# A change to a kernel

A Trainium2 kernel in raw Bass for eight cores. Each change is traced through the code before it is run; then its result is given, and at the end why.

## The inputs

From the reference program:

~~~python
D_MODEL = 1024
BATCH = 4
SEQ = 4096
DEPTH = 1
CHUNK = 64
Q_BLOCK = 128
HEAD_DIM = 64
ROPE_THETA = 10000.0
EPS = 1e-6
N_DIFF_HEADS = 4
DIFF_V_DIM = 2 * HEAD_DIM
DIFF_QK = N_DIFF_HEADS * 2 * HEAD_DIM
DIFF_V = N_DIFF_HEADS * DIFF_V_DIM
N_FOX_HEADS = 8
FOX_W = N_FOX_HEADS * HEAD_DIM
MIX_W = DIFF_V + FOX_W
PROJ_WIDTHS = (DIFF_QK, DIFF_QK, DIFF_V, FOX_W, FOX_W, FOX_W, N_FOX_HEADS)
D_IN = sum(PROJ_WIDTHS)
N_GROUPS = 4
EXPERTS_PER_GROUP = 4
N_EXPERTS = N_GROUPS * EXPERTS_PER_GROUP
TOP_K_IN_GROUP = 2
D_EXPERT = D_MODEL // 2
def setup_inputs(seed: int = 0) -> dict:
    key = jax.random.key(seed)
    ks = jax.random.split(key, 20)
    f32 = jnp.float32
    nrm = lambda k, shape, s: jax.random.normal(k, shape, f32) * s
    gain = lambda k, shape: 1.0 + 0.02 * jax.random.normal(k, shape, f32)
    return {
        "x": jax.random.normal(ks[0], (BATCH, SEQ, D_MODEL), f32),
        "norm_attn_g": gain(ks[1], (DEPTH, D_MODEL)),
        "w_in": nrm(ks[2], (DEPTH, D_MODEL, D_IN), D_MODEL ** -0.5),
        "b_forget": jax.random.uniform(ks[3], (DEPTH, N_FOX_HEADS), f32, 1.0, 4.0),
        "lambda_q1": nrm(ks[4], (DEPTH, HEAD_DIM), 0.1),
        "lambda_k1": nrm(ks[5], (DEPTH, HEAD_DIM), 0.1),
        "lambda_q2": nrm(ks[6], (DEPTH, HEAD_DIM), 0.1),
        "lambda_k2": nrm(ks[7], (DEPTH, HEAD_DIM), 0.1),
        "diff_norm_g": gain(ks[8], (DEPTH, DIFF_V_DIM)),
        "w_out": nrm(ks[9], (DEPTH, MIX_W, D_MODEL), MIX_W ** -0.5),
        "norm_ffn_g": gain(ks[10], (DEPTH, D_MODEL)),
        "router_group_w": nrm(ks[11], (DEPTH, D_MODEL, N_GROUPS), D_MODEL ** -0.5),
        "router_group_b": nrm(ks[12], (DEPTH, N_GROUPS), 0.01),
        "router_expert_w": nrm(ks[13], (DEPTH, D_MODEL, N_EXPERTS), D_MODEL ** -0.5),
        "router_expert_b": nrm(ks[14], (DEPTH, N_EXPERTS), 0.01),
        "w_gate": nrm(ks[15], (DEPTH, N_EXPERTS, D_MODEL, D_EXPERT), D_MODEL ** -0.5),
        "w_up": nrm(ks[16], (DEPTH, N_EXPERTS, D_MODEL, D_EXPERT), D_MODEL ** -0.5),
        "w_down": nrm(ks[17], (DEPTH, N_EXPERTS, D_EXPERT, D_MODEL), D_EXPERT ** -0.5),
        "norm_final_g": gain(ks[18], (D_MODEL,)),
    }
~~~

## The kernel

This version passes the check below. Parts that the changes do not touch are left out, as marked.

~~~python
import numpy as np
import ml_dtypes
from contextlib import ExitStack
import concourse.bass as bass
import concourse.mybir as mybir
from concourse.bass_utils import run_bass_kernel_spmd
F32 = mybir.dt.float32
BF16 = mybir.dt.bfloat16
I32 = mybir.dt.int32
AF = mybir.ActivationFunctionType
ALU = mybir.AluOpType
AX = mybir.AxisListType
EPS = 1e-6
LAM_INIT = 0.8 - 0.6 * 1.0
NEXP = 16
CAP = 512
NSLOT = NEXP * CAP
# ... lines 18 to 46 left out
def build():
# ... lines 48 to 52 left out
    w_in = din("w_in", [1024, 3080])
# ... lines 54 to 75 left out
    wg_d = din("wg", [16, 1024, 512])
    wu_d = din("wu", [16, 1024, 512])
    wd_d = din("wd", [16, 512, 1024])
# ... lines 79 to 84 left out
    with ExitStack() as es:
        uniq = [0]
        def sb(sc, name, shape, dt):
            uniq[0] += 1
            return sc.enter_context(nc.sbuf_tensor("s%d_%s" % (uniq[0], name), list(shape), dt))
        def sem(sc, name):
            uniq[0] += 1
            return sc.enter_context(nc.semaphore("m%d_%s" % (uniq[0], name)))
# ... lines 93 to 107 left out
        def w_cols(ap):
            return ap.rearrange("(c p) n -> p c n", p=128)
# ... lines 110 to 187 left out
        with ExitStack() as pa:
# ... lines 189 to 197 left out
            with ExitStack() as sw:
# ... lines 199 to 229 left out
                with nc.Block() as block:
# ... lines 231 to 247 left out
                    def _(e):
# ... lines 249 to 252 left out
                        for blk in range(NBLK):
                            if blk + 2 < NBLK:
                                sweep_act(e, t, blk + 2)
                            if blk < 8:
                                for tt in range(4):
                                    n = blk * 4 + tt
                                    e.wait_ge(v_done, n + 1)
                                    e.activation(out=Vd[:, n, :, 0:128],
                                                 in_=banks[6 + tt % 2][:].rearrange("p (h d) -> p h d", h=4),
                                                 func=AF.Copy).then_inc(v_kept, 1)
                    @block.vector
                    def _(e):
# ... lines 265 to 281 left out
                        for blk in range(NBLK):
                            if blk + 2 < NBLK:
                                sweep_dve(e, t, blk + 2, hT_free)
                            b2 = blk % 2
                            e.wait_ge(trig_in[b2], 32 * (blk // 2 + 1))
                            for h in range(4):
# ... lines 288 to 292 left out
                                e.tensor_tensor(out=t1[k % 2][:], in0=banks[ba][:], in1=ct[b2][:], op=ALU.mult).then_inc(turned_by, 1)
                                e.wait_ge(projected, 2 * k + 2)
                                e.tensor_tensor(out=t2[k % 2][:], in0=banks[bb][:], in1=sn[b2][:], op=ALU.mult).then_inc(turned_by, 1)
                    @block.gpsimd
                    def _(e):
                        e.dma_start(out=wA[:], in_=w_cols(w_in[:, 512:1024])).then_inc(wA_in, 16)
                        e.dma_start(out=wB[:], in_=w_cols(wks_d)).then_inc(wB_in, 16)
                        e.dma_start(out=wC[:], in_=w_cols(w_in[:, 1024:1536])).then_inc(wC_in, 16)
                        for blk in range(NBLK):
                            if blk == 8:
                                e.wait_ge(projected, 64)
                                e.dma_start(out=wA[:], in_=w_cols(w_in[:, 0:512])).then_inc(wA_in, 16)
                                e.dma_start(out=wB[:], in_=w_cols(wqs_d)).then_inc(wB_in, 16)
# ... lines 306 to 527 left out
        with ExitStack() as pb:
# ... lines 529 to 541 left out
            with ExitStack() as sw:
# ... lines 543 to 565 left out
                with nc.Block() as block:
# ... lines 567 to 576 left out
                    def _(e):
                        e.dma_start(out=wA[:], in_=w_cols(w_in[:, 2048:2560])).then_inc(wA_in, 16)
                        e.dma_start(out=wB[:], in_=w_cols(w_in[:, 2560:3072])).then_inc(wB_in, 16)
                        e.dma_start(out=wF[:], in_=w_cols(w_in[:, 3072:3080])).then_inc(wF_in, 16)
                        e.wait_ge(projected, 32)
                        e.dma_start(out=wA[:], in_=w_cols(w_in[:, 1536:2048])).then_inc(wA_in, 16)
                    @block.scalar
                    def _(e):
                        sweep_act(e, t, 0)
                        sweep_act(e, t, 1)
                        for blk in range(NBLK):
                            if blk + 2 < NBLK:
                                sweep_act(e, t, blk + 2)
                            for hp in range(4):
# ... lines 591 to 594 left out
                                e.activation(out=dst, in_=banks[2 + k % 3][:], func=AF.Copy,
# ... lines 596 to 832 left out
        with ExitStack() as pc:
# ... lines 834 to 841 left out
            with ExitStack() as c1:
# ... lines 843 to 903 left out
                with nc.Block() as block:
                    @block.sync
                    def _(e):
                        e.dma_start(out=rw32[:], in_=w_cols(rw_d)).then_inc(const_in, 16)
# ... lines 908 to 918 left out
                    def _(e):
# ... lines 920 to 926 left out
                        for tk in range(16):
                            for k in range(2):
# ... lines 929 to 933 left out
                                e.activation(out=hmT32[tk % 2][:, 4 * k:4 * k + 4, :], in_=banks[bk][:].rearrange("p (c t) -> p c t", c=4),
                                             func=AF.Copy).then_inc(hm_kept, 1)
# ... lines 936 to 940 left out
                    def _(e):
                        e.dma_start(out=wo[:], in_=w_cols(w_out)).then_inc(wo_in, 16)
# ... lines 943 to 1002 left out
                        e.wait_ge(rt_step, 10)
                        e.scalar_tensor_tensor(out=EL2[:], in0=oh1[:], scalar=-1e30, in1=EL[:], op0=ALU.mult, op1=ALU.add).then_inc(rt_step, 1)
                        e.wait_ge(rt_step, 11)
                        e.tensor_reduce(out=m2[:], in_=EL2[:], axis=AX.X, op=ALU.max).then_inc(rt_step, 1)
                        e.wait_ge(rt_step, 12)
                        e.tensor_tensor(out=oh2[:], in0=EL2[:], in1=bc3(m2, 16), op=ALU.is_equal).then_inc(rt_step, 1)
                        e.wait_ge(rt_step, 13)
                        e.tensor_tensor(out=dd[:], in0=m2[:], in1=m1[:], op=ALU.subtract).then_inc(rt_step, 1)
                        e.wait_ge(rt_exp, 2)
                        e.tensor_scalar(out=w1[:], in0=dd[:], scalar1=1.0, scalar2=None, op0=ALU.add).then_inc(rt_step, 1)
                        e.wait_ge(rt_step, 15)
                        e.reciprocal(out=w1[:], in_=w1[:]).then_inc(rt_step, 1)
                        e.wait_ge(rt_step, 16)
                        e.tensor_tensor(out=w1[:], in0=w1[:], in1=gw[:], op=ALU.mult).then_inc(rt_step, 1)
                        e.wait_ge(rt_step, 17)
                        e.tensor_tensor(out=w2[:], in0=dd[:], in1=w1[:], op=ALU.mult).then_inc(rt_step, 1)
                        e.tensor_copy(out=w12[:, 0, :], in_=w1[:]).then_inc(rt_step, 1)
                        e.tensor_tensor(out=Mb[:], in0=oh1[:], in1=oh2[:], op=ALU.add).then_inc(rt_step, 1)
                        e.wait_ge(rt_step, 18)
                        e.tensor_copy(out=w12[:, 1, :], in_=w2[:]).then_inc(rt_step, 1)
                        e.wait_ge(ranked, 2)
                        e.tensor_reduce(out=cmax[:], in_=banks[1][:, 0:16], axis=AX.X, op=ALU.max).then_inc(rt_step, 1)
                        e.wait_ge(rt_step, 22)
                        e.tensor_scalar(out=cmax[:], in0=cmax[:], scalar1=OVF_AT, scalar2=None, op0=ALU.is_gt).then_inc(rt_step, 1)
                        e.wait_ge(rt_step, 23)
                        e.tensor_copy(out=ovf[:], in_=cmax[:]).then_inc(rt_step, 1)
                        rank = banks[0][:, 0:256].rearrange("p (a b) -> p a b", a=16)
                        e.tensor_tensor(out=slotf[:], in0=rank, in1=ebase[:], op=ALU.add).then_inc(rt_step, 1)
                        e.wait_ge(rt_step, 25)
                        e.tensor_tensor(out=okf[:], in0=slotf[:], in1=ebase[:], op=ALU.subtract).then_inc(rt_step, 1)
                        e.wait_ge(rt_step, 26)
                        e.tensor_scalar(out=okf[:], in0=okf[:], scalar1=float(CAP), scalar2=1.0e6, op0=ALU.is_ge, op1=ALU.mult).then_inc(rt_step, 1)
                        e.wait_ge(rt_step, 27)
                        e.tensor_tensor(out=slotf[:], in0=slotf[:], in1=okf[:], op=ALU.add).then_inc(rt_step, 1)
                        e.wait_ge(rt_step, 28)
                        e.tensor_tensor(out=okf[:], in0=slotf[:], in1=oh1[:], op=ALU.mult).then_inc(rt_step, 1)
                        e.wait_ge(rt_step, 29)
                        e.tensor_reduce(out=posf[:, 0, :], in_=okf[:], axis=AX.X, op=ALU.add).then_inc(rt_step, 1)
                        e.wait_ge(rt_step, 30)
                        e.tensor_tensor(out=okf[:], in0=slotf[:], in1=oh2[:], op=ALU.mult).then_inc(rt_step, 1)
                        e.wait_ge(rt_step, 31)
                        e.tensor_reduce(out=posf[:, 1, :], in_=okf[:], axis=AX.X, op=ALU.add).then_inc(rt_step, 1)
                        e.wait_ge(rt_step, 32)
                        e.tensor_copy(out=pos[:], in_=posf[:]).then_inc(pos_ok, 1)
                        e.tensor_tensor(out=oh1[:], in0=oh1[:], in1=bc3(w1, 16), op=ALU.mult).then_inc(rt_step, 1)
                        e.tensor_tensor(out=oh2[:], in0=oh2[:], in1=bc3(w2, 16), op=ALU.mult).then_inc(rt_step, 1)
                        e.wait_ge(rt_step, 34)
                        e.tensor_tensor(out=comb[:], in0=oh1[:], in1=oh2[:], op=ALU.add)
                    @block.tensor
                    def _(e):
                        e.wait_ge(wo_in, 16)
                        for tk in range(16):
                            for hf in range(2):
                                if tk >= 1:
                                    e.wait_ge(x2_ok, 2 * tk - 1 + hf)
                                mm_group(e, banks[hf][:], [(OT[:, c, tk * 128:(tk + 1) * 128], wo[:, c, hf * 512:(hf + 1) * 512]) for c in range(8)]
                                         ).then_inc(out_done, 1)
                        e.wait_ge(const_in, 16 * 7)
                        for tk in range(16):
                            e.wait_ge(hm_ok, tk + 1)
                            for k in range(2):
                                bk = 2 + 2 * (tk % 2) + k
                                if tk >= 2:
                                    e.wait_ge(hm_kept, 2 * (tk - 2) + k + 1)
                                for c in range(4 * k, 4 * k + 4):
                                    last = e.transpose(out=banks[bk][:, (c % 4) * 128:(c % 4 + 1) * 128],
                                                       in_=hm32[tk % 2][:, c * 128:(c + 1) * 128], identity=identf[:])
                                last.then_inc(hm_turned, 1)
                            e.wait_ge(hm_kept, 2 * tk + 2)
                            if tk >= 2:
                                e.wait_ge(logit_ok, tk - 1)
                            mm_group(e, banks[6 + tk % 2][:, 0:20], [(hmT32[tk % 2][:, c, :], rw32[:, c, :]) for c in range(8)]
                                     ).then_inc(routed, 1)
                        e.wait_ge(rt_step, STEP_MB)
                        for tk in range(16):
                            last = mm_group(e, banks[0][:, tk * 16:(tk + 1) * 16],
                                            [(onesb[:], Mb[:, tp, :]) for tp in range(tk)] + [(ustrict[:], Mb[:, tk, :])])
                        last.then_inc(ranked, 1)
                        mm_group(e, banks[1][:, 0:16], [(onesb[:], Mb[:, tp, :]) for tp in range(16)]).then_inc(ranked, 1)
            with ExitStack() as c2:
# ... lines 1083 to 1089 stand in the diff
                xgT = [sb(c2, "xgT%d" % i, [128, 8, CAP], BF16) for i in range(2)]
                ysb = [sb(c2, "ysb%d" % i, [128, 1024], F32) for i in range(2)]
                ygl = []
                for wb in wgb + wub + wdb:
# ... lines 1094 to 1140 stand in the diff
                    if gq >= 2:
                        e.wait_ge(s["silued"], gq - 1)
                    mm_group(e, banks[bg][:], [(wgb[b2][:, c, ft * 128:(ft + 1) * 128], rhs_of(c)) for c in range(8)]).then_inc(s["gated"], 1)
                    if gq >= 2:
                        e.wait_ge(s["acted"], gq - 1)
                    mm_group(e, banks[bu][:], [(wub[b2][:, c, ft * 128:(ft + 1) * 128], rhs_of(c)) for c in range(8)]).then_inc(s["gated"], 1)
                def act_silu(e, s, gq):
                    e.wait_ge(s["gated"], 2 * gq + 1)
                    if gq >= 2:
                        e.wait_ge(s["acted"], gq - 1)
                    e.activation(out=sg[gq % 2][:], in_=banks[0 if gq % 2 == 0 else 2][:], func=AF.Silu).then_inc(s["silued"], 1)
                def dve_gate(e, s, b2, ft, gq):
                    e.wait_ge(s["silued"], gq + 1)
                    e.wait_ge(s["gated"], 2 * gq + 2)
                    e.tensor_tensor(out=aT[b2][:, ft, :], in0=sg[gq % 2][:], in1=banks[1 if gq % 2 == 0 else 3][:],
                                    op=ALU.mult).then_inc(s["acted"], 1)
                sp = sems_moe("s_")
                xg_in = [sem(c2, "xg_in%d" % i) for i in range(4)]
                xg_turned = sem(c2, "xg_turned")
                xgT_ok = sem(c2, "xgT_ok")
                ys_out = [sem(c2, "ys_out%d" % i) for i in range(2)]
                yg_in = [sem(c2, "yg_in%d" % i) for i in range(NY)]
                yg_used = sem(c2, "yg_used")
# ... lines 1164 to 1172 stand in the diff
                            if q >= 4:
                                e.wait_ge(xg_turned, q - 3)
                            e.dma_start(out=xg[q % 4][:], in_=xs_d[q * 128:(q + 1) * 128, :]).then_inc(xg_in[q % 4], 16)
                    fetch(0)
                    for ex in range(NEXP):
                        if ex + 1 < NEXP:
                            fetch(ex + 1)
                        for j in range(NJ):
                            y = ex * NJ + j
# ... lines 1182 to 1187 stand in the diff
                    e.wait_ge(sp["downed"], 8 * NEXP)
                    for i in range(32):
                        if i >= NY:
                            e.wait_ge(yg_used, 2 * (i - NY + 1))
                        e.indirect_dma_start(out=ygl[i % NY], out_offset=None, in_=ys_d[:, :],
# ... lines 1193 to 1212 stand in the diff
                            q = ex * NJ + j
                            e.wait_ge(xg_turned, q + 1)
                            if ex >= 2:
                                e.wait_ge(sp["gated"], 8 * (ex - 1))
# ... lines 1217 to 1230 stand in the diff
                            y = ex * NJ + j
                            e.wait_ge(sp["downed"], 2 * y + 1)
# ... lines 1233 to 1240 stand in the diff
                        if i % 2 == 1:
                            e.wait_ge(yg_used, 2 * i)
                        for hf in range(2):
                            e.scalar_tensor_tensor(out=x2[:, tk, hf * 512:(hf + 1) * 512], in0=ygl[i % NY][:, hf * 512:(hf + 1) * 512],
                                                   scalar=w12[:, i % 2, tk:tk + 1], in1=x2[:, tk, hf * 512:(hf + 1) * 512],
                                                   op0=ALU.mult, op1=ALU.add).then_inc(yg_used, 1)
                def sparse_pe(e):
                    def turn(ex):
                        for j in range(NJ):
                            q = ex * NJ + j
                            e.wait_ge(xg_in[q % 4], 16 * (q // 4 + 1))
                            if q >= 2:
                                e.wait_ge(xgT_ok, q - 1)
                            pTv = banks[6 + q % 2][:].bitcast(BF16)
                            for c in range(8):
                                last = e.transpose(out=pTv[:, c * 128:(c + 1) * 128], in_=xg[q % 4][:, c * 128:(c + 1) * 128], identity=identb[:])
                            last.then_inc(xg_turned, 1)
                    turn(0)
# ... lines 1259 to 1273 stand in the diff
                                if y >= 1:
# ... lines 1275 to 1293 stand in the diff
                                gq = (ex * 4 + tb) * 4 + ft
                                if tb >= 1 or ex >= 2:
                                    e.wait_ge(de["downed"], 8 * ((ex * 4 + tb) if tb else (ex - 1) * 4))
                                dve_gate(e, de, ex % 2, ft, gq)
                            for tt in range(4):
                                tk = tb * 4 + tt
                                for hf in range(2):
                                    y = ((ex * 4 + tb) * 4 + tt) * 2 + hf
                                    e.wait_ge(de["downed"], y + 1)
                                    if ex >= 1:
                                        e.wait_ge(y_added, y - 31)
# ... lines 1305 to 1319 stand in the diff
                            for tt in range(4):
                                for hf in range(2):
                                    y = ((ex * 4 + tb) * 4 + tt) * 2 + hf
                                    if y >= 4:
                                        e.wait_ge(y_added, y - 3)
                                    mm_group(e, banks[4 + y % 4][:], [(aT[b2][:, ft, tt * 128:(tt + 1) * 128], wdb[b2][:, ft, hf * 512:(hf + 1) * 512])
                                                                      for ft in range(4)]).then_inc(de["downed"], 1)
                with nc.Block() as block:
                    @block.sync
                    def _(e):
                        e.reg_load(br_sp, ovf[0:1, 0:1])
                        with e.If_eq(br_sp, 0):
# ... lines 1332 to 1338 stand in the diff
                        e.reg_load(br_act, ovf[0:1, 0:1])
                        with e.If_eq(br_act, 0):
                            sparse_act(e)
                            e.nop()
                        with e.Else():
                            dense_act(e)
                            e.nop()
                    @block.vector
                    def _(e):
                        e.reg_load(br_dve, ovf[0:1, 0:1])
                        with e.If_eq(br_dve, 0):
                            sparse_dve(e)
                            e.nop()
                        with e.Else():
                            dense_dve(e)
                            e.nop()
                    @block.gpsimd
                    def _(e):
                        e.reg_load(br_pool, ovf[0:1, 0:1])
                        with e.If_eq(br_pool, 0):
# ... lines 1359 to 1364 stand in the diff
                        e.reg_load(br_pe, ovf[0:1, 0:1])
                        with e.If_eq(br_pe, 0):
                            sparse_pe(e)
                            e.nop()
                        with e.Else():
                            dense_pe(e)
                            e.nop()
            with ExitStack() as c3:
                gbn = sb(c3, "gbn", [128, 1024], F32)
                ob = [sb(c3, "ob%d" % i, [128, 1024], F32) for i in range(2)]
                g_in = sem(c3, "g_in")
                squared = sem(c3, "squared")
                rooted = sem(c3, "rooted")
                rs_ok = sem(c3, "rs_ok")
                ob_ok = sem(c3, "ob_ok")
                stored = [sem(c3, "stored%d" % i) for i in range(2)]
                with nc.Block() as block:
                    @block.sync
                    def _(e):
                        e.dma_start(out=gbn[:], in_=g_fin.broadcast_to([128, 1024])).then_inc(g_in, 16)
                        for tk in range(16):
                            e.wait_ge(ob_ok, tk + 1)
                            e.dma_start(out=out[tk * 128:(tk + 1) * 128, :], in_=ob[tk % 2][:]).then_inc(stored[tk % 2], 16)
                        e.wait_ge(stored[0], 16 * 8)
                        e.wait_ge(stored[1], 16 * 8)
                    @block.scalar
                    def _(e):
                        for tk in range(16):
                            if tk >= 1:
                                e.wait_ge(squared, tk)
                            e.activation(out=junk[:], in_=x2[:, tk, :], func=AF.Square, accum_out=ssc[:, tk:tk + 1]).then_inc(squared, 1)
                        e.wait_ge(squared, 16)
                        e.activation(out=ssc[:], in_=ssc[:], func=AF.Sqrt, scale=1.0 / 1024, bias=EPS).then_inc(rooted, 1)
                    @block.vector
                    def _(e):
                        e.wait_ge(rooted, 1)
                        e.reciprocal(out=ssc[:], in_=ssc[:]).then_inc(rs_ok, 1)
                        e.wait_ge(rs_ok, 1)
                        e.wait_ge(g_in, 16)
                        for tk in range(16):
                            if tk >= 2:
                                e.wait_ge(stored[tk % 2], 16 * (tk // 2))
                            e.scalar_tensor_tensor(out=ob[tk % 2][:], in0=x2[:, tk, :], scalar=ssc[:, tk:tk + 1], in1=gbn[:],
                                                   op0=ALU.mult, op1=ALU.mult).then_inc(ob_ok, 1)
    return nc
def _const_tables():
    f32 = np.float32
    inv_freq = (f32(1.0) / (f32(10000.0) ** (np.arange(0, 64, 2, dtype=f32) / f32(64)))).astype(f32)
    pos = np.arange(4096, dtype=f32)
    ang = (pos[:, None] * inv_freq[None, :]).astype(f32)
    cos = np.cos(ang).astype(f32)
    sin = np.sin(ang).astype(f32)
    r = np.arange(128)
    dh = r % 64
    cosT = cos[:, dh % 32].T.copy()
    sgn = np.where(dh < 32, -1.0, 1.0).astype(f32)
    sinT = (sin[:, dh % 32].T * sgn[:, None]).astype(f32)
    return cosT, sinT
def _masks(hf):
    k = np.arange(128)[:, None, None]
    r = np.arange(4)[None, :, None]
    q = np.arange(256)[None, None, :]
    md = np.zeros((128, 2, 4, 256), np.float32)
    mf = np.zeros((128, 2, 4, 256), np.float32)
    for par in range(2):
        if par == 0:
            kb = r
            j = 0 if hf == 0 else 1
        else:
            kb = 4 + r
            j = 3 if hf == 0 else 2
        s = kb * 128 + k
        t = j * 256 + q
        mf[:, par] = np.where(s <= t, 3e38, 0.0)
        md[:, par] = np.where((s // 64) <= (t // 64), 3e38, 0.0)
    return (md.reshape(128, 2, 1024).astype(ml_dtypes.bfloat16),
            mf.reshape(128, 2, 1024).astype(ml_dtypes.bfloat16))
def own_tokens(hf):
    return np.concatenate([np.arange(j * 256, (j + 1) * 256) for j in own_qtiles(hf)])
def prep(inputs):
    f32 = np.float32
    x = np.asarray(inputs["x"], f32)
    w_in = np.ascontiguousarray(np.asarray(inputs["w_in"], f32)[0])
# ... lines 1448 to 1450 left out
    common = {
        "w_in": w_in,
        "wqs": swap_cols(w_in[:, 0:512]),
        "wks": swap_cols(w_in[:, 512:1024]),
# ... lines 1455 to 1505 left out
~~~

## The check

Each version is built for the chip and then run in the instruction-level simulator with its race detector on. The run must end, and the outputs must be finite and agree with the reference within bounds. A version can fail by a data race, a semaphore race, a deadlock, NaN or inf, wrong values, a read of memory that it has not written, or a refusal by the build. The simulator fills memory that was never written with NaN and refuses most reads of bytes that still belong to an earlier tile. The race detector takes semaphore waits and drains, with what follows from them, as order. Queue order serves between TensorE's matmuls and transposes, except in the row-tile case below; on another engine it does not order a compute instruction's write after an earlier compute instruction's read, whatever the distance. It also counts as data races, when nothing orders them, two engines on one PSUM bank and 32-partition quadrant, reads included; two matmuls from different row tiles of one tiling mode into one bank and quadrant; and two Pool instructions in which different Q7 cores both read or both write the same 16 partitions, the cores being counted from each operand's start partition. A wait on an engine's compute instruction covers its earlier compute instructions. Most reads of SBUF or PSUM bytes last written under another tensor's name are refused, padding included.

## Change 1, to the kernel above

~~~diff
--- before.py
+++ after.py
@@ -1083,7 +1083,6 @@
                 wgb = [sb(c2, "wgb%d" % i, [128, 8, 512], BF16) for i in range(2)]
                 wub = [sb(c2, "wub%d" % i, [128, 8, 512], BF16) for i in range(2)]
                 wdb = [sb(c2, "wdb%d" % i, [128, 4, 1024], BF16) for i in range(2)]
-                stg = [sb(c2, "stg%d" % i, [128, 1024], F32) for i in range(3)]
                 aT = [sb(c2, "aT%d" % i, [128, 4, 512], BF16) for i in range(2)]
                 sg = [sb(c2, "sg%d" % i, [128, 512], F32) for i in range(2)]
                 xg = [sb(c2, "xg%d" % i, [128, 1024], BF16) for i in range(4)]
@@ -1094,47 +1093,20 @@
                     v = wb[:].rearrange("p a b -> p (a b)").bitcast(F32)
                     ygl += [v[:, 0:1024], v[:, 1024:2048]]
                 NY = len(ygl)
-                def piece_src(ex, k):
-                    if k < 8:
-                        w = wg_d if k < 4 else wu_d
-                        return w[ex, (k % 4) * 256:(k % 4 + 1) * 256, :].rearrange("(c p) n -> p c n", p=128)
-                    return wd_d[ex, (k - 8) * 128:(k - 7) * 128, :]
-                def piece_stage(ex, k):
-                    s = stg[(ex * 12 + k) % 3][:]
-                    return s.rearrange("p (c n) -> p c n", c=2) if k < 8 else s
-                def piece_dst(ex, k):
-                    if k < 8:
-                        w = wgb if k < 4 else wub
-                        return w[ex % 2][:, 2 * (k % 4):2 * (k % 4) + 2, :]
-                    return wdb[ex % 2][:, k - 8, :]
-                CAST_AT = {"ft0": (0, 1), "ft1": (2,), "ft2": (3, 4), "ft3": (5,), "j0": (6, 7), "j1": (8,), "j2": (9, 10, 11), "j3": ()}
-                ALL12 = tuple(range(12))
                 def sems_moe(pfx):
-                    s = {n: sem(c2, pfx + n) for n in ("cast_v", "cast_a", "gated", "silued", "acted", "downed", "y_v", "y_a")}
-                    s["w_in"] = [sem(c2, pfx + "w_in%d" % i) for i in range(3)]
+                    s = {n: sem(c2, pfx + n) for n in ("gated", "silued", "acted", "downed", "y_v", "y_a")}
+                    for n in ("wg_in", "wu_in", "wd_in"):
+                        s[n] = [sem(c2, "%s%s%d" % (pfx, n, i)) for i in range(2)]
                     return s
-                def sp_weights(e, s, ex):
-                    for k in ALL12:
-                        q = ex * 12 + k
-                        if q >= 3:
-                            e.wait_ge(s["cast_v"] if (q - 3) % 2 == 0 else s["cast_a"], (q - 3) // 2 + 1)
-                        e.dma_start(out=piece_stage(ex, k), in_=piece_src(ex, k)).then_inc(s["w_in"][q % 3], 16)
-                def cast_v(e, s, ex, ks, gu_each, dn_each):
-                    for k in ks:
-                        if k % 2 == 0:
-                            q = ex * 12 + k
-                            e.wait_ge(s["w_in"][q % 3], 16 * (q // 3 + 1))
-                            if ex >= 2:
-                                e.wait_ge(s["gated"] if k < 8 else s["downed"], (gu_each if k < 8 else dn_each) * (ex - 1))
-                            e.tensor_copy(out=piece_dst(ex, k), in_=piece_stage(ex, k)).then_inc(s["cast_v"], 1)
-                def cast_a(e, s, ex, ks, gu_each, dn_each):
-                    for k in ks:
-                        if k % 2 == 1:
-                            q = ex * 12 + k
-                            e.wait_ge(s["w_in"][q % 3], 16 * (q // 3 + 1))
-                            if ex >= 2:
-                                e.wait_ge(s["gated"] if k < 8 else s["downed"], (gu_each if k < 8 else dn_each) * (ex - 1))
-                            e.activation(out=piece_dst(ex, k), in_=piece_stage(ex, k), func=AF.Copy).then_inc(s["cast_a"], 1)
+                def pool_weights(e, s, ex, gu_each, dn_each):
+                    b2 = ex % 2
+                    if ex >= 2:
+                        e.wait_ge(s["gated"], gu_each * (ex - 1))
+                    e.dma_start(out=wgb[b2][:], in_=w_cols(wg_d[ex])).then_inc(s["wg_in"][b2], 16)
+                    e.dma_start(out=wub[b2][:], in_=w_cols(wu_d[ex])).then_inc(s["wu_in"][b2], 16)
+                    if ex >= 2:
+                        e.wait_ge(s["downed"], dn_each * (ex - 1))
+                    e.dma_start(out=wdb[b2][:], in_=w_cols(wd_d[ex])).then_inc(s["wd_in"][b2], 16)
                 def pe_gate_up(e, s, ex, ft, gq, rhs_of):
                     b2 = ex % 2
                     bg, bu = (0, 1) if gq % 2 == 0 else (2, 3)
@@ -1164,9 +1136,6 @@
                 de = sems_moe("d_")
                 y_added = sem(c2, "y_added")
                 def sparse_sp(e):
-                    for ex in range(NEXP):
-                        sp_weights(e, sp, ex)
-                def sparse_pool(e):
                     def fetch(ex):
                         for j in range(NJ):
                             q = ex * NJ + j
@@ -1182,6 +1151,9 @@
                             e.wait_ge(sp["y_v"], y + 1)
                             e.wait_ge(sp["y_a"], y + 1)
                             e.dma_start(out=ys_d[y * 128:(y + 1) * 128, :], in_=ysb[y % 2][:]).then_inc(ys_out[y % 2], 16)
+                def sparse_pool(e):
+                    for ex in range(NEXP):
+                        pool_weights(e, sp, ex, 8, 8)
                     e.reg_mov(bcreg, NSLOT - 1)
                     e.wait_ge(ys_out[0], 16 * NEXP * NJ // 2)
                     e.wait_ge(ys_out[1], 16 * NEXP * NJ // 2)
@@ -1193,20 +1165,15 @@
                                              in_offset=bass.IndirectOffsetOnAxis(ap=pos[:, i % 2, i // 2:i // 2 + 1], axis=0),
                                              bounds_check=bcreg, oob_is_err=False).then_inc(yg_in[i % NY], 16)
                 def sparse_act(e):
-                    cast_a(e, sp, 0, ALL12, 8, 8)
                     for ex in range(NEXP):
                         for ft in range(4):
                             act_silu(e, sp, ex * 4 + ft)
-                            if ex + 1 < NEXP:
-                                cast_a(e, sp, ex + 1, CAST_AT["ft%d" % ft], 8, 8)
                         for j in range(NJ):
                             y = ex * NJ + j
                             e.wait_ge(sp["downed"], 2 * y + 2)
                             if y >= 2:
                                 e.wait_ge(ys_out[y % 2], 16 * (y // 2))
                             e.activation(out=ysb[y % 2][:, 512:1024], in_=banks[5][:], func=AF.Copy).then_inc(sp["y_a"], 1)
-                            if ex + 1 < NEXP:
-                                cast_a(e, sp, ex + 1, CAST_AT["j%d" % j], 8, 8)
                 def sparse_dve(e):
                     def keep_xgT(ex):
                         for j in range(NJ):
@@ -1217,14 +1184,11 @@
                             e.tensor_copy(out=xgT[ex % 2][:, :, j * 128:(j + 1) * 128],
                                           in_=banks[6 + q % 2][:].bitcast(BF16).rearrange("p (c t) -> p c t", c=8)).then_inc(xgT_ok, 1)
                     keep_xgT(0)
-                    cast_v(e, sp, 0, ALL12, 8, 8)
                     for ex in range(NEXP):
                         for ft in range(4):
                             if ex >= 2:
                                 e.wait_ge(sp["downed"], 8 * (ex - 1))
                             dve_gate(e, sp, ex % 2, ft, ex * 4 + ft)
-                            if ex + 1 < NEXP:
-                                cast_v(e, sp, ex + 1, CAST_AT["ft%d" % ft], 8, 8)
                         if ex + 1 < NEXP:
                             keep_xgT(ex + 1)
                         for j in range(NJ):
@@ -1233,8 +1197,6 @@
                             if y >= 2:
                                 e.wait_ge(ys_out[y % 2], 16 * (y // 2))
                             e.tensor_copy(out=ysb[y % 2][:, 0:512], in_=banks[4][:]).then_inc(sp["y_v"], 1)
-                            if ex + 1 < NEXP:
-                                cast_v(e, sp, ex + 1, CAST_AT["j%d" % j], 8, 8)
                     for i in range(32):
                         tk = i // 2
                         e.wait_ge(yg_in[i % NY], 16 * (i // NY + 1))
@@ -1259,15 +1221,14 @@
                     for ex in range(NEXP):
                         b2 = ex % 2
                         e.wait_ge(xgT_ok, 4 * ex + 4)
-                        e.wait_ge(sp["cast_v"], 6 * ex + 4)
-                        e.wait_ge(sp["cast_a"], 6 * ex + 4)
+                        e.wait_ge(sp["wg_in"][b2], 16 * (ex // 2 + 1))
+                        e.wait_ge(sp["wu_in"][b2], 16 * (ex // 2 + 1))
                         for ft in range(4):
                             pe_gate_up(e, sp, ex, ft, ex * 4 + ft, lambda c: xgT[b2][:, c, :])
                         if ex + 1 < NEXP:
                             turn(ex + 1)
                         e.wait_ge(sp["acted"], 4 * ex + 4)
-                        e.wait_ge(sp["cast_v"], 6 * ex + 6)
-                        e.wait_ge(sp["cast_a"], 6 * ex + 6)
+                        e.wait_ge(sp["wd_in"][b2], 16 * (ex // 2 + 1))
                         for j in range(NJ):
                             y = ex * NJ + j
                             for hf in range(2):
@@ -1275,19 +1236,15 @@
                                     e.wait_ge(sp["y_a"] if hf else sp["y_v"], y)
                                 mm_group(e, banks[4 + hf][:], [(aT[b2][:, ft, j * 128:(j + 1) * 128], wdb[b2][:, ft, hf * 512:(hf + 1) * 512])
                                                                for ft in range(4)]).then_inc(sp["downed"], 1)
-                def dense_sp(e):
+                def dense_pool(e):
                     for ex in range(NEXP):
-                        sp_weights(e, de, ex)
+                        pool_weights(e, de, ex, 32, 32)
                 def dense_act(e):
-                    cast_a(e, de, 0, ALL12, 32, 32)
                     for ex in range(NEXP):
                         for tb in range(4):
                             for ft in range(4):
                                 act_silu(e, de, (ex * 4 + tb) * 4 + ft)
-                            if tb == 0 and ex + 1 < NEXP:
-                                cast_a(e, de, ex + 1, ALL12, 32, 32)
                 def dense_dve(e):
-                    cast_v(e, de, 0, ALL12, 32, 32)
                     for ex in range(NEXP):
                         for tb in range(4):
                             for ft in range(4):
@@ -1305,15 +1262,14 @@
                                     e.scalar_tensor_tensor(out=x2[:, tk, hf * 512:(hf + 1) * 512], in0=banks[4 + y % 4][:],
                                                            scalar=comb[:, tk, ex:ex + 1], in1=x2[:, tk, hf * 512:(hf + 1) * 512],
                                                            op0=ALU.mult, op1=ALU.add).then_inc(y_added, 1)
-                            if tb == 0 and ex + 1 < NEXP:
-                                cast_v(e, de, ex + 1, ALL12, 32, 32)
                 def dense_pe(e):
                     for ex in range(NEXP):
                         b2 = ex % 2
                         for tb in range(4):
                             if tb == 0:
-                                e.wait_ge(de["cast_v"], 6 * ex + 6)
-                                e.wait_ge(de["cast_a"], 6 * ex + 6)
+                                e.wait_ge(de["wg_in"][b2], 16 * (ex // 2 + 1))
+                                e.wait_ge(de["wu_in"][b2], 16 * (ex // 2 + 1))
+                                e.wait_ge(de["wd_in"][b2], 16 * (ex // 2 + 1))
                             for ft in range(4):
                                 pe_gate_up(e, de, ex, ft, (ex * 4 + tb) * 4 + ft, lambda c: hmT[:, c, tb * 512:(tb + 1) * 512])
                             e.wait_ge(de["acted"], (ex * 4 + tb) * 4 + 4)
@@ -1332,7 +1288,6 @@
                             sparse_sp(e)
                             e.nop()
                         with e.Else():
-                            dense_sp(e)
                             e.nop()
                     @block.scalar
                     def _(e):
@@ -1359,6 +1314,7 @@
                             sparse_pool(e)
                             e.nop()
                         with e.Else():
+                            dense_pool(e)
                             e.nop()
                     @block.tensor
                     def _(e):
~~~

### Trace

1. Hunks in order.
- (1) `stg`, three [128, 1024] F32 tiles, is removed.
- (2) The staging and cast helpers go. `sems_moe` drops `cast_v`, `cast_a` and `w_in[3]`, and gains `wg_in`, `wu_in`, `wd_in` with two semaphores each. `pool_weights` is new and writes `wgb`, `wub`, `wdb`.
- (3)–(4) `sparse_sp` now holds the `xg` fetches and the `ys_d` stores. `sparse_pool` holds the weights and then the gathers.
- (5)–(7) Casts leave `sparse_act` and `sparse_dve`.
- (8) PE waits for the DMA semaphores in place of the cast counts.
- (9)–(11) The dense path gets the same treatment, as `dense_pool`.
- (12)–(13) SP's Else holds only a nop, and Pool's Else calls `dense_pool`.

2. Shapes of the new DMA. `w_cols` is `"(c p) n -> p c n", p=128`.
- `wg_d[ex]` is [1024, 512], giving [128, 8, 512], which equals `wgb[b2][:]`.
- `wd_d[ex]` is [512, 1024], giving [128, 4, 1024], which equals `wdb`.
- Old piece k=5 took `wu` rows 256..511 into c = 2, 3, and piece 9 took `wd` rows 128..255 into c = 1. The new layout puts the same rows at the same c, so the values match.

3. Is the cast legal? SP copied `wg_d` into F32 `stg`, and casting during DMA belongs to SWDGE in the Trainium skill's DMA page, so the source is F32. The new DMA is F32 to BF16 and is issued by Pool through `pool_weights`, the engine that page requires. One gate or up weight DMA has 1024 runs of 512 elements. The kernel's Pool already issues three copies of [1024, 512] through `w_cols` at its start, so the shape is not new there.

4. Are the moved DMAs legal on SP? The fetch is `out=xg[q % 4][:], in_=xs_d[...]`, with `xg` BF16. The store is `ys_d <- ysb`, with `ysb` F32 and the gather target `ygl` also F32. A cast on SP would be refused. The declarations of `xs_d` and `ys_d` are left out. Nothing printed shows a dtype different from the tiles, so this remains an unclosed risk and not a finding.

5. WAR on weight slots, sparse. Each ft increments `gated` twice, so one expert gives 8.
- ex=0 and ex=1 issue at once into slots 0 and 1.
- ex=2 waits `gated` >= 8, meaning all gate and up matmuls of ex 0 are done, then writes `wgb[0]` and `wub[0]`. It waits `downed` >= 8 (4 j × 2 hf) before `wdb[0]`.
- ex=9 waits 64 for each, covering experts 0..7, the last of which used slot 1.
- ex=15 waits 112, covering experts 0..13.

Each `then_inc` comes from a PE group on that data, and a wait on PE covers earlier PE work. The slots are free when written.

6. RAW and semaphore ambiguity. PE waits `wg_in[b2]` >= `16 * (ex // 2 + 1)`: 16 for ex 0 and 1, 80 for ex 9, 128 for ex 15. Could two DMAs in flight share one semaphore? The skill warns that partial counts may then mix. The DMA for ex=2 on `wg_in[0]` issues only after `gated` >= 8, and PE reached that count after its own wait for 16. The same holds for `wu_in`. For `wd_in`, `downed` >= 8 follows PE's wait for `wd_in[0]`. Never more than one is outstanding per semaphore, so each full count has one meaning.

7. Dense counts. `gated` grows by 4 tb × 4 ft × 2 = 32 per expert, and `downed` by 4 × 4 × 2 = 32. `pool_weights(e, de, ex, 32, 32)` agrees. PE waits for all three semaphores at tb == 0, before the first gate of that expert.

8. Does removing the casts remove an order that others used?
- `act_silu` waits `gated` and `acted` >= gq-1 before reusing `sg`.
- `dve_gate` waits `silued` and `gated`, and the sparse loop keeps `downed` >= 8*(ex-1) before overwriting `aT`.
- `keep_xgT` keeps `gated` >= 8*(ex-1) for `xgT`.
- Both copies into `ysb` keep `ys_out[y % 2]` >= 16*(y//2).
- PE's `y_v`/`y_a` waits guard banks 4 and 5, and `silued`/`acted` guard banks 0–3.

None of these refers to a cast count. On dense, `y_added` and `downed` are intact.

9. SP's sequence for deadlock. `fetch(0)` issues q=0..3 freely. In ex=0, `fetch(1)` has q=4 waiting `xg_turned` >= 1 and q=7 waiting 4; `turn(0)` supplies these with DVE's `keep_xgT(0)` giving `xgT_ok`. Then stores y=0..3 wait `y_v` and `y_a`. PE runs `turn(1)` before the down groups and needs `xg_in` for q=4..7, which SP has already issued. In a middle trip, ex=8 fetches q=36..39 needing `xg_turned` up to 36, and `turn(8)` ran inside PE's ex=7. At ex=15 there is no fetch. Pool blocks only on `gated` and `downed` of expert ex-2, while PE needs weights no later than ex-1 to reach them, already issued. No cycle closes.

10. Cross-engine order of `xs_d`. The scatter that fills it stands in left-out code of an earlier block. The old `sparse_pool` began directly with `fetch(0)`, without a wait, so any wait for the scatter lies earlier. SP's `reg_load(br_sp, ovf[0:1, 0:1])` reads DVE's result with no semaphore, and passes the check, so the block boundary orders engines across it. A completion wait done there carries to SP too; the wait itself is unseen.

11. Gathers over weight memory. `ygl` views `wgb`, `wub`, `wdb`: 6 tiles × 2 = 12 = NY. Pool now waits `ys_out` >= 512 on each parity (64 stores, 32 per parity) and `downed` >= 128. Does a weight DMA still run then? PE reaches 128 after waiting all three semaphores for ex=14 and ex=15, so the weights have landed and been read. The `ys_d` stores by SP are complete at the `ys_out` waits, which closes RAW on `ys_d`. At i=12, `yg_used` >= 2 guards reuse of `ygl[0]`.

12. Leftovers. Every line of the c2 scope's old users of `stg`, `CAST_AT`, `ALL12` and `sp_weights` is deleted, and `dense_sp` is no longer called. Semaphores rise by one per `sems_moe` call (5 out, 6 in), two in total; SBUF shrinks by 12 KiB per partition. SP's Else keeps a nop.

13. Weighing. No fault was found. The riskiest new access is the Pool DMA into a weight slot that PE may still be reading, closed by `e.wait_ge(s["gated"], gu_each * (ex - 1))` and its `downed` twin. What remains is a refusal if `xs_d` or `ys_d` is declared with another dtype, which printed lines cannot settle. The forecast is a pass.

Verdict before the run: it passes the check (chance of passing: 88 in 100).

### Result

The version passed the check.

## Why change 1 passed

A near version failed with a semaphore race:

~~~text
SemaphoreRace: PE (I-27643) waits for semaphore $230 m299_d_wg_in >= 16, which can be met by Pool (I-25054) (incremented it to 16) and also by Pool (I-25057) (incremented it to 32): on hardware the wait may pass after either.
~~~

From that version to this one:

~~~diff
--- before.py
+++ after.py
@@ -1095,14 +1095,17 @@
                 NY = len(ygl)
                 def sems_moe(pfx):
-                    return {n: sem(c2, pfx + n) for n in ("wg_in", "wu_in", "wd_in", "gated", "silued", "acted", "downed", "y_v", "y_a")}
+                    s = {n: sem(c2, pfx + n) for n in ("gated", "silued", "acted", "downed", "y_v", "y_a")}
+                    for n in ("wg_in", "wu_in", "wd_in"):
+                        s[n] = [sem(c2, "%s%s%d" % (pfx, n, i)) for i in range(2)]
+                    return s
                 def pool_weights(e, s, ex, gu_each, dn_each):
                     b2 = ex % 2
                     if ex >= 2:
                         e.wait_ge(s["gated"], gu_each * (ex - 1))
-                    e.dma_start(out=wgb[b2][:], in_=w_cols(wg_d[ex])).then_inc(s["wg_in"], 16)
-                    e.dma_start(out=wub[b2][:], in_=w_cols(wu_d[ex])).then_inc(s["wu_in"], 16)
+                    e.dma_start(out=wgb[b2][:], in_=w_cols(wg_d[ex])).then_inc(s["wg_in"][b2], 16)
+                    e.dma_start(out=wub[b2][:], in_=w_cols(wu_d[ex])).then_inc(s["wu_in"][b2], 16)
                     if ex >= 2:
                         e.wait_ge(s["downed"], dn_each * (ex - 1))
-                    e.dma_start(out=wdb[b2][:], in_=w_cols(wd_d[ex])).then_inc(s["wd_in"], 16)
+                    e.dma_start(out=wdb[b2][:], in_=w_cols(wd_d[ex])).then_inc(s["wd_in"][b2], 16)
                 def pe_gate_up(e, s, ex, ft, gq, rhs_of):
                     b2 = ex % 2
@@ -1219,6 +1222,6 @@
                         b2 = ex % 2
                         e.wait_ge(xgT_ok, 4 * ex + 4)
-                        e.wait_ge(sp["wg_in"], 16 * (ex + 1))
-                        e.wait_ge(sp["wu_in"], 16 * (ex + 1))
+                        e.wait_ge(sp["wg_in"][b2], 16 * (ex // 2 + 1))
+                        e.wait_ge(sp["wu_in"][b2], 16 * (ex // 2 + 1))
                         for ft in range(4):
                             pe_gate_up(e, sp, ex, ft, ex * 4 + ft, lambda c: xgT[b2][:, c, :])
@@ -1226,5 +1229,5 @@
                             turn(ex + 1)
                         e.wait_ge(sp["acted"], 4 * ex + 4)
-                        e.wait_ge(sp["wd_in"], 16 * (ex + 1))
+                        e.wait_ge(sp["wd_in"][b2], 16 * (ex // 2 + 1))
                         for j in range(NJ):
                             y = ex * NJ + j
@@ -1265,7 +1268,7 @@
                         for tb in range(4):
                             if tb == 0:
-                                e.wait_ge(de["wg_in"], 16 * (ex + 1))
-                                e.wait_ge(de["wu_in"], 16 * (ex + 1))
-                                e.wait_ge(de["wd_in"], 16 * (ex + 1))
+                                e.wait_ge(de["wg_in"][b2], 16 * (ex // 2 + 1))
+                                e.wait_ge(de["wu_in"][b2], 16 * (ex // 2 + 1))
+                                e.wait_ge(de["wd_in"][b2], 16 * (ex // 2 + 1))
                             for ft in range(4):
                                 pe_gate_up(e, de, ex, ft, (ex * 4 + tb) * 4 + ft, lambda c: hmT[:, c, tb * 512:(tb + 1) * 512])
~~~

The weak spot is weight arrival. `pool_weights` waits for nothing at ex=0 and ex=1, so two experts' loads are in flight together.

In the near version both incremented a single `wg_in`. The message names Pool I-25054 (to 16) and I-25057 (to 32) as both able to meet PE's `>= 16`. The ids are three apart, so they are likely the ex=0 and ex=1 `wg_d` loads with three DMAs per expert. The run names only `d_wg_in`; the same fault in `wu_in`, `wd_in` and the `s_` set is likely, not run.

The rule behind the message: a wait for a count races with an increment that it did not count but that could fill the count in place of a counted one, when that increment is ordered neither after the wait nor after the increments that it counted. Nothing orders the ex=1 load after PE's wait or after the landing of the ex=0 load. The Trainium skill's DMA page agrees: SWDGE's 16 engines each post +1 independently, so increments from a later DMA can fill an earlier count, and it asks for one semaphore per in-flight slot.

Here `s[n] = [sem(c2, "%s%s%d" % (pfx, n, i)) for i in range(2)]` splits by slot. ex=2 increments `wg_in[0]` again only after `e.wait_ge(s["gated"], gu_each * (ex - 1))`. PE reaches that count only after its wait for 16. `downed` does the same for `wd_in`. So `16 * (ex // 2 + 1)` has one meaning. The same two waits also keep a load off weights still being read.

On a chip. No chip run of this version is shown, and a pass in the simulator leaves that open.

The trace in hindsight. Step 6 decided it: it found one outstanding DMA per semaphore, which is what the near version lacked.

Step 1 is false in "(12)–(13)": the diff has twelve hunks; SP's Else is the eleventh and Pool's the twelfth.

Step 9 is false in "Pool blocks only on `gated` and `downed` of expert ex-2": `sparse_pool` afterwards also waits for `ys_out` at 512 per parity, for all 128 of `downed`, and for `yg_used`. None closes a cycle.

Step 4 left the dtypes of `xs_d` and `ys_d` open; the build accepted the moved DMAs, which settles that. Step 10 rested on the left-out scatter wait and on an inference about the block boundary, drawn from the unguarded `reg_load` of `ovf`; the pass reports no race at that `reg_load`.

To carry over. When staged loads are replaced by DMAs straight into double-buffered slots, and a wait counts one load and not the total of all that are in flight, check that slots whose loads can be in flight together have their own semaphores and that the next load on a semaphore is issued only after a wait implying that the consumer has passed the previous count, or that the loads it counted have landed.
